# A change to a kernel

A Trainium2 kernel in raw Bass. Each change is traced through the code before it is run; then its result is given, and at the end why.

## The inputs

From the reference program:

~~~python
D_MODEL = 1024
BATCH = 1
SEQ = 512
DEPTH = 2
GRID_W = 64
CTX_LEN = 256
HEAD_DIM = 64
MIX_WIDTH = D_MODEL
ATT_WIDTH = MIX_WIDTH // 2
RET_WIDTH = MIX_WIDTH // 4
FOURIER_WIDTH = MIX_WIDTH - ATT_WIDTH - RET_WIDTH
ATT_Q_HEADS = ATT_WIDTH // HEAD_DIM
ATT_KV_HEADS = ATT_Q_HEADS // 4
ATT_GROUP = ATT_Q_HEADS // ATT_KV_HEADS
KV_WIDTH = ATT_KV_HEADS * HEAD_DIM
WINDOW = 128
BLOCK = 128
RET_HEADS = RET_WIDTH // HEAD_DIM
RET_CHUNK = 128
FOURIER_GROUPS = 4
FOURIER_DIM = FOURIER_WIDTH // FOURIER_GROUPS
PROJ_SIZES = (ATT_WIDTH, KV_WIDTH, KV_WIDTH, RET_WIDTH, RET_WIDTH, RET_WIDTH, RET_WIDTH, RET_WIDTH, FOURIER_WIDTH)
PROJ_WIDTH = ATT_WIDTH + 2 * KV_WIDTH + 5 * RET_WIDTH + FOURIER_WIDTH
D_FF = 4 * D_MODEL
N_MOD = 6
ROPE_BASE = 10000.0
EPS = 1e-6
NEG_INF = -1e30
kernel_name = 'hybrid_parallel_heads_dit_block'
_drawn_inputs = setup_inputs
def setup_inputs(seed: int = 0) -> dict:
    key = jax.random.key(seed)
    ks = jax.random.split(key, 20)
    f32 = jnp.float32
    def nrm(k, shape, scale):
        return jax.random.normal(k, shape, f32) * scale
    base_logit = jnp.asarray(np.log(2.0 ** (5 + np.arange(RET_HEADS)) - 1.0), f32)
    return {
        'x': nrm(ks[0], (BATCH, SEQ, D_MODEL), 1.0),
        'c': nrm(ks[1], (BATCH, D_MODEL), 1.0),
        'ctx': nrm(ks[2], (BATCH, CTX_LEN, D_MODEL), 1.0),
        'c_ctx': nrm(ks[3], (D_MODEL,), 1.0),
        'w_mod': nrm(ks[4], (DEPTH, D_MODEL, N_MOD * D_MODEL), 0.5 * D_MODEL ** -0.5),
        'b_mod': nrm(ks[5], (DEPTH, N_MOD * D_MODEL), 0.01),
        'norm1_g': 1.0 + nrm(ks[6], (DEPTH, D_MODEL), 0.01),
        'norm2_g': 1.0 + nrm(ks[7], (DEPTH, D_MODEL), 0.01),
        'w_in': nrm(ks[8], (DEPTH, D_MODEL, PROJ_WIDTH), D_MODEL ** -0.5),
        'w_out': nrm(ks[9], (DEPTH, MIX_WIDTH, D_MODEL), MIX_WIDTH ** -0.5),
        'q_norm_g': 1.0 + nrm(ks[10], (DEPTH, HEAD_DIM), 0.01),
        'k_norm_g': 1.0 + nrm(ks[11], (DEPTH, HEAD_DIM), 0.01),
        'attn_sink': nrm(ks[12], (DEPTH, ATT_Q_HEADS), 0.5),
        'ret_decay_logit': base_logit[None, None, :] + nrm(ks[13], (DEPTH, 2, RET_HEADS), 0.1),
        'ret_gn_g': 1.0 + nrm(ks[14], (DEPTH, RET_WIDTH), 0.01),
        'fourier_w': nrm(ks[15], (DEPTH, FOURIER_GROUPS, FOURIER_DIM, FOURIER_DIM), FOURIER_DIM ** -0.5),
        'w_ff1': nrm(ks[16], (DEPTH, D_MODEL, D_FF), D_MODEL ** -0.5),
        'w_ff2': nrm(ks[17], (DEPTH, D_FF, D_MODEL), D_FF ** -0.5),
    }
def setup_inputs(seed=0):
    import zlib
    import numpy as np
    out = dict(_drawn_inputs(seed))
    spreads = {}
    factors = {'norm1_g': 8.0,
     'norm2_g': 8.0,
     'q_norm_g': 8.0,
     'k_norm_g': 8.0,
     'attn_sink': 8.0,
     'ret_gn_g': 8.0}
    for name, (base, spread) in spreads.items():
        noise = np.random.default_rng([zlib.crc32(name.encode()), seed]).standard_normal(out[name].shape)
        drawn = base * np.exp(spread * noise) if base else spread * noise
        out[name] = jnp.asarray(drawn.astype(out[name].dtype))
    for name, factor in factors.items():
        out[name] = (out[name] * factor).astype(out[name].dtype)
    return out
~~~

## The kernel

This version passes the check below. Parts that the changes do not touch are left out, as marked.

~~~python
import concourse.bass as bass
from concourse import mybir
from contextlib import ExitStack
P = 128
D, DEPTH, LAT, CTX = 1024, 2, 512, 256
KT = D // P
NT, NL = (LAT + CTX) // P, LAT // P
COLS = LAT + CTX
HD = 64
PROJ = 2304
GROUPS = [(0, 512), (512, 512), (1024, 512), (1536, 512), (2048, 256)]
DFF = 4096
# ... lines 13 to 15 left out
UP, UO, UF = 18, 8, 64
UL = UP + UO + UF
NMOD = 48
MCH = 512
# ... lines 20 to 28 left out
    for g, (_, n) in enumerate(GROUPS):
# ... lines 30 to 34 left out
def build(nc, a):
# ... lines 36 to 38 left out
    def sb(name, shape, dt=fp32):
        return stack.enter_context(nc.sbuf_tensor(name, shape, dt))
    def overlay(*plans):
        got = []
        for n, plan in enumerate(plans):
            inner = ExitStack()
            target = stack if n == len(plans) - 1 else inner
            got.append([target.enter_context(nc.sbuf_tensor(*p)) for p in plan])
            inner.close()
        return got
    X = sb("X", [P, KT, COLS])
    (rs,), (Ahi, Alo) = overlay(
        [("ret_scratch", [P, 18, 512], fp32)],
        [("Ahi", [P, KT, COLS], f32r), ("Alo", [P, KT, COLS], f32r)])
    (Xin, rows, maskf, modst), (Zs, Zc), (SD,), (Pb, PTs, AO, _, qs, kh, kl), (Hhi, Hlo, tmpt), (Pq, Pk, Pr, Pg, Pu) = overlay(
# ... lines 54 to 57 left out
        [("Pb", [P, 2, 640], fp32), ("PTs", [P, 2, 640], fp32), ("AO", [P, 512], fp32), ("skip_Pk", [P, NT, 512], fp32),
         ("qs", [P, 2, 2, 4, P], f32r), ("kh", [P, 2, COLS], f32r), ("kl", [P, 2, COLS], f32r)],
        [("Hhi", [P, 2, CHUNK, COLS], f32r), ("Hlo", [P, 2, CHUNK, COLS], f32r), ("tmpt", [P, 1536], fp32)],
# ... lines 61 to 68 stand in the diff
        [("qT", [P, 4, COLS], fp32), ("kT", [P, COLS], fp32), ("rqT", [P, 2, COLS], fp32), ("rkT", [P, 2, COLS], fp32)])
    raw = sb("raw", [P, 2, UE])
    modraw = sb("modraw", [P, 2, UE])
# ... lines 72 to 78 stand in the diff
    ropeg = sb("ropeg", [P, NL, 4, HD])
    decay = sb("decay", [P, 2, 4, P])
    WCS = sb("WCS", [P, 2, 2, P])
    bmodT = sb("bmodT", [P, DEPTH, NMOD])
    parT = sb("parT", [P, 48])
    csil = sb("csil", [P, KT, 2])
    modT = sb("modT", [P, DEPTH, NMOD, 2])
    gs = sb("gs", [P, DEPTH, 2, KT, 2])
# ... lines 87 to 90 left out
    dlog = sb("dlog", [P, DEPTH, 8])
    lgt = sb("lgt", [P, 4, 16])
# ... lines 93 to 105 left out
    epst = sb("epst", [P, 1])
    def pb(name, n):
        return stack.enter_context(nc.psum_tensor(name, [P, n], fp32))
    psA, psB, psS = pb("psA", 1024), pb("psB", 1024), pb("psS", 1024)
    pair = [psA, psB]
# ... lines 111 to 121 stand in the diff
    mod_in = [stack.enter_context(nc.semaphore(f"mod_in{i}")) for i in range(2)]
    modst_in = [stack.enter_context(nc.semaphore(f"modst_in{i}")) for i in range(NST)]
    evac_index, n = {}, 0
    for l in range(DEPTH):
        for g, t, _ in proj_tiles(l):
            n += 2 if g == 2 else 1
            evac_index[l, g, t] = n
    TT = [NT, NL]
    CW = [COLS, LAT]
    SPLITS = [[(0, 512), (512, 256)], [(0, 512)]]
# ... lines 132 to 138 left out
    TR_FIRST = [0, len(trs[0])]
    WALK = [[4, 5, 0, 1, 2, 3], [5, 4, 3, 2, 1, 0]]
    ITEMS = []
# ... lines 142 to 162 left out
        return rs[:, 14 + 2 * (t % 2) + d, :]
    def kv_at(e):
        bank = (ps6[:, :], ps7[:, :], psS[:, 0:512], psS[:, 512:1024])[e // 2 % 4]
# ... lines 166 to 171 stand in the diff
            return "unit_done", UP * l + j + 1
        j -= UP
        if j < UO:
            return "lin_ready", LT * l + j + 1
# ... lines 176 to 192 left out
    def _(sp):
# ... lines 194 to 206 left out
        def proj_src(l, u):
            g, part = u // 4, u % 4
            c0, n = GROUPS[g]
# ... lines 210 to 247 left out
        for l in range(DEPTH):
            u0 = l * UL
            for u in range(UP):
                dst = (r2 if u < 16 else r4)((u0 + u) % 2)
# ... lines 252 to 266 left out
            uf = u0 + UP + UO
            def half(c, mod):
                for k in range(8):
                    u = uf + 4 + c * 8 + k
                    slot = (uf + k) % 2
# ... lines 272 to 275 left out
                    if mod:
                        slot = (MOD1 + k) % 2
# ... lines 278 to 280 left out
            if l == 0:
                sp.wait_ge(S["lin_ready"], UO)
# ... lines 283 to 289 left out
        for t in range(NL):
            sp.wait_ge(S["out_a"] if t % 2 == 0 else S["out_d"], t // 2 + 1)
            sp.dma_start(a["out"][0, t * P:(t + 1) * P, :], outs[:, t, :]).then_inc(S["stored"], 16)
        sp.wait_ge(S["stored"], 16 * NL)
# ... lines 294 to 308 stand in the diff
                for d in range(2):
                    t = WALK[d][j]
                    e = 2 * j + d
                    if t < NL:
                        pool.wait_ge(S["rk_ready"], l * NL + t + 1)
                    else:
                        pool.wait_ge(S["p_ready"], evac_index[l, 2, t])
                    nc.gpsimd.tensor_tensor(kz_at(e).rearrange("p (h d) -> p h d", h=4), Pr[:, t, 0:256].rearrange("p (h d) -> p h d", h=4),
                                            ZE[:, d, :].unsqueeze(2).to_broadcast([P, 4, HD]), ALU.mult).then_inc(S["kz_ready"], 1)
            def decayed_queries(t):
                if t >= 2:
                    pool.wait_ge(S["ret_ready"], l * NT + t - 1)
                for d in range(2):
                    nc.gpsimd.tensor_tensor(xq_at(t).rearrange("p (d q n) -> p d q n", d=2, q=2)[:, d], rqT[:, :, t * P:(t + 1) * P],
                                            XQ[:, d, :, :], ALU.mult).then_inc(S["xq_ready"], 1)
# ... lines 324 to 328 left out
            for t in range(TT[l]):
                pool.wait_ge(S["p_ready"], evac_index[l, 3, t])
                nc.gpsimd.tensor_tensor(Pg[:, t, :].rearrange("p (d n) -> p d n", d=2), Pg[:, t, :].rearrange("p (d n) -> p d n", d=2),
                                        gng[:, :].unsqueeze(1).to_broadcast([P, 2, 256]), ALU.mult).then_inc(S["gg_ready"], 1)
            for t in range(TT[l]):
                if t + 2 < TT[l]:
                    decayed_queries(t + 2)
# ... lines 336 to 342 stand in the diff
            act.wait_ge(raw_in[slot], round_ * 16 + 16)
            if sem is not None:
                act.wait_ge(S[sem], value)
            nc.scalar.activation(Whi[:, slot, :], raw[:, slot, :], ACT.Copy).then_inc(S["hi_done"], 1)
# ... lines 347 to 351 left out
        def link(ins):
            ins.then_inc(S["act"], 1)
# ... lines 354 to 374 stand in the diff
            for d in range(2):
                dist = tmpt[:, (TMP_DPOS, TMP_DNEG)[d]:(TMP_DPOS, TMP_DNEG)[d] + P]
                for h in range(4):
                    nc.scalar.activation(decay[:, d, HPOS[h], :], dist, ACT.Exp, scale=lgt[:, 3, 4 * d + h:4 * d + h + 1]).then_inc(S["prep_act"], 1)
                nc.scalar.activation(ZE[:, d, :], lg[:, 4 * d:4 * d + 4], ACT.Exp, scale=tmpt[:, TMP_IDX + d:TMP_IDX + d + 1]).then_inc(S["prep_act"], 1)
                for q in range(2):
                    nc.scalar.activation(XQ[:, d, q, :], tmpt[:, TMP_XI + d * P:TMP_XI + (d + 1) * P], ACT.Exp, scale=lgp[:, d, q:q + 1]).then_inc(S["prep_act"], 1)
            nc.scalar.activation(CD[:, :, :], lgp[:, :, :], ACT.Exp, scale=float(P)).then_inc(S["prep_act"], 1)
        act.wait_ge(S["pool_init"], 3)
        act.wait_ge(S["par_ready"], 2)
        nc.scalar.activation(csil[:, :, :], parT[:, 32:48].rearrange("p (s k) -> p k s", s=2), ACT.Silu).then_inc(S["csil_ready"], 1)
        for m in range(KT):
            act.wait_ge(S["xT_ready"], m + 1)
            nc.scalar.activation(X[:, m, :], pair[m % 2][:, 0:COLS], ACT.Copy).then_inc(S["x_ready"], 1)
            if m:
                stat_squares(0, m - 1, COLS, S["x_ready"], m)
        stat_squares(0, KT - 1, COLS, S["x_ready"], KT)
        hi_static(0)
        hi_static(1)
# ... lines 394 to 407 stand in the diff
                        sem, value = proj_signal(l, g, t)
                        act.wait_ge(S[sem], value)
                        dst, src = PG[g][:, t, 0:w], tokbank[t][:, 0:w]
                        if g == 0:
                            dst = dst.rearrange("p (j a d) -> p a j d", j=4, a=2)
                            src = src.rearrange("p (a j d) -> p a j d", a=2, j=4)
                        if g == 2:
                            nc.scalar.activation(dst[:, 0:256], src[:, 0:256], ACT.Copy, scale=HD ** -0.5).then_inc(S["p_ready"], 1)
                            nc.scalar.activation(dst[:, 256:512], src[:, 256:512], ACT.Copy).then_inc(S["p_ready"], 1)
# ... lines 417 to 422 stand in the diff
            for j, (kind, i) in enumerate(trs[l]):
                act.wait_ge(S["tr_ready"], TR_FIRST[l] + j + 1)
                src = pair[(TR_FIRST[l] + j) % 2]
                if kind == "q":
                    dst, src = qT[:, :, i * P:(i + 1) * P], src[:, 0:512].rearrange("p (a b) -> p a b", a=4)
                elif kind == "k":
                    dst, src = kT[:, :], src[:, 0:COLS]
                else:
                    dst, src = (rqT if kind == "rq" else rkT)[:, i, 0:CW[l]], src[:, 0:CW[l]]
                nc.scalar.activation(dst, src, ACT.Copy).then_inc(S["tr_evac"], 1)
            act.wait_ge(S["mod_used"], DFT_FIRST[l] + NL)
            nc.scalar.activation(Zs[:, 0, :, :].rearrange("p a b -> p (a b)"), psA[:, :], ACT.Copy).then_inc(S["za_evac"], 1)
            if l == 0:
                act.wait_ge(S["mod_used"], DFT_FIRST[0] + NL + 1)
                nc.scalar.activation(Zc[:, :, :, :].rearrange("p a b c -> p (a b c)"), psS[:, :], ACT.Copy).then_inc(S["zc_evac"], 1)
# ... lines 438 to 468 left out
            for s in range(n_items + 5):
# ... lines 470 to 476 left out
                if s < n_items:
                    it = ITEM_FIRST[l] + s
                    _, b, h, k = ITEMS[it]
                    if k == 2 and b + 1 < TT[l]:
                        query_hi(b + 1)
                    ks, _, _ = band(b)
# ... lines 483 to 487 left out
                    nc.scalar.activation(Pb[:, it % 2, 0:w], pair[it % 2][:, 0:w], ACT.Exp, bias=nm[:, q, h:h + 1],
                                         scale=HD ** -0.5, accum_out=den[:, q, h:h + 1]).then_inc(S["s_exp"], 1)
# ... lines 490 to 530 left out
    def _(dve):
        V = nc.vector
        counts = {}
        def link(ins, sem="dve"):
            counts[sem] = counts.get(sem, 0) + 1
            ins.then_inc(S[sem], 1)
            dve.wait_ge(S[sem], counts[sem])
        def bc(ap, axis, shape):
            return ap.unsqueeze(axis).to_broadcast(shape)
        def mod_unit(w, wd, part, src, acc):
            step = 0
            for kk in range(2):
                for s in range(2):
# ... lines 544 to 550 left out
                    if new:
                        ins = V.tensor_scalar(acc[:, s, :], src[:, kk * MCH:(kk + 1) * MCH], col, None, ALU.mult)
                    else:
                        ins = V.scalar_tensor_tensor(out=acc[:, s, :], in0=src[:, kk * MCH:(kk + 1) * MCH], scalar=col,
                                                     in1=acc[:, s, :], op0=ALU.mult, op1=ALU.add)
                    step += 1
                    ins.then_inc(S["mod_step"] if step < 4 else S["mod_used"], 1)
        def mod_reduce(l, chunk, g):
            dve.wait_ge(S["modp_ready"], g + 1)
            for s, ps in ((0, ps6), (1, ps7)):
                V.tensor_reduce(modT[:, l, bass.ds(chunk * 4, 4), s], ps[:, :].rearrange("p (t k) -> p t k", t=4),
                                axis=AX, op=ALU.add).then_inc(S["mod_red"], 1)
            dve.wait_ge(S["mod_red"], g * 2 + 2)
            V.tensor_tensor(modT[:, l, bass.ds(chunk * 4, 4), :], modT[:, l, bass.ds(chunk * 4, 4), :],
                            bc(bmodT[:, l, bass.ds(chunk * 4, 4)], 2, [P, 4, 2]), ALU.add).then_inc(S["mod_evac"], 1)
        def gain(l, k):
            g = parT[:, 16 * k + 8 * l:16 * k + 8 * l + 8]
            link(V.scalar_tensor_tensor(out=gs[:, l, k, :, :], in0=modT[:, l, 24 * k + 8:24 * k + 16, :], scalar=1.0,
                                        in1=bc(g, 2, [P, 8, 2]), op0=ALU.add, op1=ALU.mult))
# ... lines 570 to 590 stand in the diff
                link(V.tensor_tensor(ropeg[:, :, 2 * i, :], rope[:, :, 0, :], bc(g, 1, [P, NL, HD]), ALU.mult))
                for f in range(2):
                    gsw = g.rearrange("p (r f i) -> p r f i", r=2, f=2)[:, :, 1 - f, :]
                    o = ropeg[:, :, 2 * i + 1, :].rearrange("p t (r f i) -> p t r f i", r=2, f=2)
# ... lines 595 to 613 stand in the diff
                link(V.tensor_copy(WCS[q, :, :, 64 * s:64 * s + 64],
                                   ps7[q, 0:256].rearrange("p (a b c) -> p a b c", a=2, b=2)), "prep_wd")
        dve.wait_ge(S["pool_init"], 3)
# ... lines 617 to 624 left out
        for w in range(16):
            if w % 4 == 0 and w >= 8:
                mod_reduce(0, w // 4 - 2, w // 4 - 2)
            dve.wait_ge(modst_in[w % NST], 16 * (w // NST + 1))
# ... lines 629 to 634 stand in the diff
            dve.wait_ge(S["lin_ready"], value)
            w = CW[l]
            if w > LAT:
                V.scalar_tensor_tensor(out=X[:, m, LAT:w], in0=pair[p][:, LAT:w], scalar=modT[:, l, 8 * chunk + m, 1:2],
                                       in1=X[:, m, LAT:w], op0=ALU.mult, op1=ALU.add)
            V.scalar_tensor_tensor(out=X[:, m, 0:LAT], in0=pair[p][:, 0:LAT], scalar=modT[:, l, 8 * chunk + m, 0:1],
# ... lines 641 to 648 stand in the diff
                link(V.tensor_tensor(scr[:, 1, 0:n].rearrange("p (h d) -> p h d", h=nh), v3, bc(C, 1, [P, nh, HD]), ALU.mult))
                vs = v.rearrange("p (h r f i) -> p h r f i", h=nh, r=r, f=2)
                os = scr[:, 2, 0:n].rearrange("p (h r f i) -> p h r f i", h=nh, r=r, f=2)
# ... lines 652 to 655 left out
                link(V.tensor_tensor(v, scr[:, 1, 0:n], scr[:, 2, 0:n], ALU.add), out_sem)
            def q_squares(t):
                if t < TT[l]:
                    dve.wait_ge(S["p_ready"], evac_index[l, 0, t])
# ... lines 660 to 663 left out
            def k_squares():
# ... lines 665 to 668 left out
                link(V.tensor_scalar(ssq[:, :, :], ssq[:, :, :], 1.0 / HD, EPS, ALU.mult, ALU.add), "qk_var")
            def qk_roots():
                dve.wait_ge(S["qk_sqrt"], l + 1)
                link(V.reciprocal(srt[:, :, :], srt[:, :, :]))
            def qk(t):
                for v, nh, c0, i, sem in ((Pq[:, t, :], 8, 0, 0, "q_ready"), (Pk[:, t, 0:P], 2, 8, 1, "k_ready")):
# ... lines 675 to 680 left out
                    else:
                        link(V.tensor_tensor(v3, v3, bc(qkg[:, i, :], 1, [P, nh, HD]), ALU.mult), sem)
            def rq(t):
                rotate(Pk[:, t, 256:512], 4, rope[:, t, 2, :], rope[:, t, 3, :], 1, "rq_ready")
# ... lines 685 to 697 stand in the diff
                for f, *args in work.get(u, []):
                    f(*args)
            if l == 0:
                mod_reduce(0, 10, 10)
                mod_reduce(0, 11, 11)
                dve.wait_ge(S["mod_evac"], 12)
# ... lines 704 to 706 left out
            dve.wait_ge(S["mod_used"], DFT_FIRST[l] + NL)
            V.tensor_copy(Zs[:, 1, :, :].rearrange("p a b -> p (a b)"), psB[:, :]).then_inc(S["zb_evac"], 1)
            dve.wait_ge(S["y_hi"], 2 * l + 1)
            V.tensor_tensor(Alo[:, 6:8, 0:LAT], psA[:, :].rearrange("p (a b) -> p a b", a=2), Ahi[:, 6:8, 0:LAT], ALU.subtract).then_inc(S["y_lo"], 1)
# ... lines 711 to 778 left out
            for s in range(n_items + 5):
# ... lines 780 to 787 left out
                if s < n_items:
                    it = ITEM_FIRST[l] + s
                    _, b, h, k = ITEMS[it]
# ... lines 791 to 801 left out
                if s >= 12 and (s - 12) % 8 == 0 and (s - 12) // 8 < TT[l]:
                    b = (s - 12) // 8
                    dve.wait_ge(S["aoT_hi"], l * NT + b + 1)
                    V.tensor_tensor(Alo[:, 0:4, b * P:(b + 1) * P], ps7[:, :].rearrange("p (a b) -> p a b", a=4),
# ... lines 806 to 811 stand in the diff
                dve.wait_ge(S["relu_done"], f + 1)
                V.tensor_tensor(Ab[:, k % 2, 0:w], Tb[:, k % 2, 0:w], Tb[:, k % 2, 0:w], ALU.mult).then_inc(S["h_full"], 1)
                dve.wait_ge(S["h_hi"], f + 1)
                V.tensor_tensor(Hlo[:, hpar, k, 0:w], Ab[:, k % 2, 0:w], Hhi[:, hpar, k, 0:w], ALU.subtract).then_inc(S["h_lo"], 1)
# ... lines 816 to 841 left out
                    mod_reduce(1, c * 2 + 1, c * 2 + 13)
            with dve.Fori(0, 3) as cc:
# ... lines 844 to 851 stand in the diff
                gain(1, 1)
        for t in (1, 3):
            dve.wait_ge(S["out_T"], t + 1)
            V.tensor_copy(outs[:, t, :], pair[1][:, :]).then_inc(S["out_d"], 1)
    @blk.tensor
    def _(pe):
        mm = nc.tensor.matmul
        def tr(out, in_, n=P):
            return nc.tensor.transpose(out, in_, ident[0:n, 0:n])
        def mod_sums(w, wd, acc):
            pe.wait_ge(S["mod_used"], w + 1)
            pe.wait_ge(S["mod_step"], wd * 3 + 3)
            for s, ps in ((0, ps6), (1, ps7)):
# ... lines 865 to 875 stand in the diff
                for q in range(2):
                    last = mm(ps7[:, (2 * s + q) * HD:(2 * s + q + 1) * HD], tmpt[:, TMP_C + s * P:TMP_C + (s + 1) * P], fw[:, q, :], start=True, stop=True)
            last.then_inc(S["prep_w"], 1)
        pe.wait_ge(S["consts_in"], 10 * 16)
        tr(ps7[:, 0:96], rows[0:96, 0, :], 96).then_inc(S["rows_T"], 1)
        tr(ps7[:, 96:144], rows[0:48, 1, :], 48).then_inc(S["rows_T"], 1)
# ... lines 882 to 885 left out
        for m in range(KT):
            if m >= 2:
                pe.wait_ge(S["x_ready"], m - 1)
            for t in range(NT):
# ... lines 890 to 906 stand in the diff
                nk = 2 if n == 512 else 4
                part = u % 4
                parts = 4 if n == 512 else 2
                uu = u0 + u
                pe.wait_ge(S["lo_done"], uu + 1)
                here = [(t, w) for gg, t, w in tiles if gg == g]
                for t, w in here:
                    if part == 0 and g > 0:
                        prev = max(gg for gg, tt, _ in tiles if tt == t and gg < g) if any(tt == t and gg < g for gg, tt, _ in tiles) else None
                        if prev is not None:
                            pe.wait_ge(S["p_ready"], evac_index[l, prev, t])
# ... lines 918 to 924 stand in the diff
                            cs = slice(kk * n, (kk + 1) * n)
                        ah, al = Ahi[:, k, t * P:(t + 1) * P], Alo[:, k, t * P:(t + 1) * P]
                        wh, wl = Whi[:, uu % 2, cs], Wlo[:, uu % 2, cs]
                        first, fin = part == 0 and kk == 0, part == parts - 1 and kk == nk - 1
# ... lines 929 to 931 left out
                        last = mm(out, al, wh, start=False, stop=fin)
                    if t == here[-1][0]:
                        last.then_inc(S["unit_done"], 1)
                    elif part == parts - 1:
# ... lines 936 to 943 stand in the diff
            tb = [[0, 0, 0, 0], [NT, NT, NL, NL]][l]
            for j, (kind, i) in enumerate(trs[l]):
                if TR_FIRST[l] + j >= 2:
                    pe.wait_ge(S["tr_evac"], TR_FIRST[l] + j - 1)
                dst = pair[(TR_FIRST[l] + j) % 2]
# ... lines 949 to 956 left out
                else:
                    pe.wait_ge(S["rq_ready"], tb[2] + NL)
# ... lines 959 to 1010 left out
            for s in range(TT[l] + 4):
                if s < TT[l]:
# ... lines 1013 to 1016 left out
                    for h in range(4):
                        q = slice(64 * (h % 2), 64 * (h % 2) + 64)
                        c0 = 512 * (h % 2) + P * (h // 2)
# ... lines 1020 to 1026 left out
                    for d in range(2):
                        for q in range(2):
                            c0 = (t % 2) * 512 + d * 256 + q * P
                            mm(psS[:, c0:c0 + P], xq_at(t)[:, (2 * d + q) * P:(2 * d + q + 1) * P], SD[:, d, WALK[d].index(t), q, :], start=(d == 0 and q == 0), stop=False)
                if 1 <= s < TT[l] + 1:
                    t, r = s - 1, l * NT + s - 1
                    pe.wait_ge(S["md_ready"], 2 * r + 2)
                    for d in range(2):
                        for h in range(4):
                            c0 = (t % 2) * 512 + d * 256 + h * HD
# ... lines 1037 to 1051 left out
            for s in range(n_items + 5):
                if s < n_items:
                    it = ITEM_FIRST[l] + s
                    _, b, h, k = ITEMS[it]
# ... lines 1056 to 1061 left out
                    dst = pair[it % 2]
# ... lines 1063 to 1085 left out
                if 3 <= s < n_items + 3:
                    it = ITEM_FIRST[l] + s - 3
                    _, b, h, k = ITEMS[it]
# ... lines 1089 to 1096 left out
                if s >= 12 and (s - 12) % 8 == 0 and (s - 12) // 8 < TT[l]:
# ... lines 1098 to 1100 left out
                        pe.wait_ge(S["aoT_lo"], l * NT + b)
                    for q in range(4):
# ... lines 1103 to 1114 stand in the diff
                return last
            k8 = [k * P for k in range(KT)]
            for u in range(UO):
                uu = u0 + UP + u
# ... lines 1119 to 1137 stand in the diff
                    m = 2 * k + o
                    g = c * 8 + m
                    if m < 2:
                        pe.wait_ge(S["relu_done"], 32 * l + c * 4 + 7 + m)
                    else:
                        pe.wait_ge(S["resid_done"], 72 * l + 8 + g - 1)
# ... lines 1144 to 1150 stand in the diff
                    uu = uf + 4 + c * 8 + k
                    slot = (uf + k) % 2
                    if k < 4:
                        f = 32 * l + 4 + c * 4 + k
                        pe.wait_ge(S["lo_done"], uu + 1)
# ... lines 1156 to 1162 stand in the diff
                        pe.wait_ge(S["mod_evac"], c * 2 + 12 + (k == 7))
                        j = 3 if k == 4 else 7
                        mod_sums(c * 8 + MOD1 + j, c * 8 + NMOD + j, macc)
            with pe.Fori(0, 3) as cc:
# ... lines 1167 to 1172 stand in the diff
                for o in range(2):
                    m = 2 * k + o
                    pe.wait_ge(S["resid_done"], 72 * l + 8 + 56 + m - 1)
# ... lines 1176 to 1187 stand in the diff
                pe.wait_ge(S["out_a"] if t % 2 == 0 else S["out_d"], t // 2)
            for m in range(KT):
                last = tr(pair[t % 2][:, m * P:(m + 1) * P], X[:, m, t * P:(t + 1) * P])
            last.then_inc(S["out_T"], 1)
# ... lines 1192 to 1249 left out
~~~

## The check

Each version is built for the chip and then run in the instruction-level simulator with its race detector on. The run must end, and the outputs must be finite and agree with the reference within bounds. A version can fail by a data race, a semaphore race, a deadlock, NaN or inf, wrong values, a read of memory that it has not written, or a refusal by the build. The simulator fills memory that was never written with NaN and refuses most reads of bytes that still belong to an earlier tile.

## Change 1, to the kernel above

~~~diff
--- before.py
+++ after.py
@@ -61,8 +61,8 @@
         [("Pq", [P, NT, 512], fp32), ("Pk", [P, NT, 512], fp32), ("Pr", [P, NT, 512], fp32),
          ("Pg", [P, NT, 512], fp32), ("Pu", [P, NT, 256], fp32)])
     PG = [Pq, Pk, Pr, Pg, Pu]
-    (Rt, Tb, Ab, sqb, macc), (outs,), (_, _, scr), (qT, kT, rqT, rkT) = overlay(
-        [("Rt", [P, COLS], fp32), ("Tb", [P, 2, COLS], fp32), ("Ab", [P, 2, COLS], fp32), ("sqb", [P, 2, COLS], fp32),
+    (Tb, Ab, sqb, _, macc), (outs,), (_, _, scr), (qT, kT, rqT, rkT) = overlay(
+        [("Tb", [P, 2, COLS], fp32), ("Ab", [P, 2, COLS], fp32), ("sqb", [P, 2, COLS], fp32), ("skip_scr", [P, COLS], fp32),
          ("macc", [P, 2, 512], fp32)],
         [("outs", [P, NL, D], fp32)],
         [("skip_q", [P, 4, COLS], fp32), ("skip_k", [P, COLS], fp32), ("scr", [P, 3, 512], fp32)],
@@ -72,7 +72,9 @@
     Whi = sb("Whi", [P, 2, UE], f32r)
     Wlo = sb("Wlo", [P, 2, UE], f32r)
     ident = sb("ident", [P, P])
-    ones = sb("ones", [P, P])
+    ones = sb("ones", [P, 1])
+    rstd = sb("rstd", [P, 2, NT])
+    warm = sb("warm", [P, 1])
     identb = sb("identb", [P, P], bf16)
     maskb = sb("maskb", [P, 2, P], bf16)
     rope = sb("rope", [P, NL, 4, HD])
@@ -111,11 +113,11 @@
     ps6, ps7 = pb("ps6", 512), pb("ps7", 512)
     tokbank = [psA[:, 0:512], psA[:, 512:1024], psB[:, 0:512], psB[:, 512:1024], psS[:, 0:512], psS[:, 512:1024]]
     names = """consts_in x_in tmp_in stored rows_T par_ready csil_ready mod_used mod_step modp_ready mod_red mod_evac xT_ready x_ready
-        stat_sq stat_used rt_sqrt dve a_full a_hi a_ready hi_done lo_done unit_done proj_ready p_ready qk_var qk_sqrt
+        stat_sq stat_used stat_done sq_sum rt_sqrt rstd_ready rb_ready dve a_full a_hi a_lo_even a_lo_odd hi_done lo_done unit_done proj_ready p_ready qk_var qk_sqrt
         q_ready k_ready rq_ready rk_ready tr_ready tr_evac za_evac zb_evac zc_evac y_ready y_hi y_lo
         kz_ready kv_ready st_ready sc_ready md_ready sd_zero xq_ready gg_ready ret_ready g_cent g_sq g_gate g_var g_sqrt ro_ready rT_ready rT_hi rT_lo
         kq_hi kq_lo qb_hi qb_lo s_ready s_max s_exp pt_ready pt_evac pv_ready es_in es_out ao_ready aoT_ready aoT_hi aoT_lo
-        lin_ready relu_done h_full h_hi h_lo resid_done prep_lg prep_e prep_act prep_w prep_wd out_T out_a out_d
+        lin_ready relu_done h_full h_hi h_lo resid_done prep_lg prep_e prep_act prep_w prep_wd prep_dm out_T out_a out_d
         act pool_init mask_ready""".split()
     S = {n: stack.enter_context(nc.semaphore(n)) for n in names}
     raw_in = [stack.enter_context(nc.semaphore(f"raw_in{i}")) for i in range(2)]
@@ -166,6 +168,11 @@
         return bank[:, (e % 2) * 256:(e % 2) * 256 + 256]
     NST_E = 2 * (NT - 1)
     Q_TR = [TR_FIRST[l] + TT[l] + 3 for l in range(DEPTH)]
+    def norm_at(j):
+        return (Tb, Ab)[j // 2 % 2][:, j % 2, :]
+    sq_sums = Ab[:, 0, :]
+    def a_lo(n, j):
+        return S[("a_lo_even", "a_lo_odd")[j % 2]], 4 * n + j // 2 + 1
     def unit_through(u):
         l, j = u // UL, u % UL
         if j < UP:
@@ -294,15 +301,28 @@
     @blk.gpsimd
     def _(pool):
         nc.gpsimd.memset(WCS[:, :, :, :], 0.0).then_inc(S["pool_init"], 1)
-        nc.gpsimd.memset(ones[:, :], 1.0 / D).then_inc(S["pool_init"], 1)
+        nc.gpsimd.memset(ones[:, :], 1.0).then_inc(S["pool_init"], 1)
         nc.gpsimd.memset(epst[:, :], EPS).then_inc(S["pool_init"], 1)
         def low_parts(u0, u1):
             with pool.Fori(u0 // 2, u1 // 2) as i:
                 for s in range(2):
                     pool.wait_ge(S["hi_done"], i * 2 + s + 1)
                     nc.gpsimd.tensor_tensor(Wlo[:, s, :], raw[:, s, :], Whi[:, s, :], ALU.subtract).then_inc(S["lo_done"], 1)
-        low_parts(0, UP + 2)
+        def norm(n, cols):
+            l, k = n // 2, n % 2
+            for j in range(1, KT, 2):
+                pool.wait_ge(S["a_hi"], 8 * n + j + 1)
+                x = norm_at(j)
+                sh = modT[:, l, 24 * k + j, :]
+                if cols > LAT:
+                    nc.vector.scalar_tensor_tensor(out=Alo[:, j, LAT:cols], in0=x[:, LAT:cols], scalar=sh[:, 1:2], in1=Ahi[:, j, LAT:cols],
+                                                   op0=ALU.add, op1=ALU.subtract)
+                nc.vector.scalar_tensor_tensor(out=Alo[:, j, 0:LAT], in0=x[:, 0:LAT], scalar=sh[:, 0:1], in1=Ahi[:, j, 0:LAT],
+                                               op0=ALU.add, op1=ALU.subtract).then_inc(S["a_lo_odd"], 1)
+        low_parts(0, 2)
         for l in range(DEPTH):
+            norm(2 * l, COLS)
+            low_parts(l * UL + 2, l * UL + UP + 2)
             pool.wait_ge(S["prep_act"], 15 * (l + 1))
             pool.wait_ge(S["unit_done"], UP * (l + 1))
             for j in range(NT - 1):
@@ -336,7 +356,9 @@
                 pool.wait_ge(S["g_sq"], l * NT + t + 1)
                 pool.wait_ge(S["gg_ready"], l * NT + t + 1)
                 nc.gpsimd.tensor_tensor(cent_at(t), cent_at(t), Pg[:, t, :], ALU.mult).then_inc(S["g_gate"], 1)
-            low_parts(l * UL + UP + 2, min((l + 1) * UL + UP + 2, DEPTH * UL))
+            low_parts(l * UL + UP + 2, l * UL + UP + UO + 2)
+            norm(2 * l + 1, CW[l])
+            low_parts(l * UL + UP + UO + 2, min((l + 1) * UL + 2, DEPTH * UL))
     @blk.scalar
     def _(act):
         def hi(slot, round_, sem, value):
@@ -354,21 +376,29 @@
             act_count[0] += 1
             act.wait_ge(S["act"], act_count[0])
         def stat_squares(n, m, cols, ready, value):
-            s = 8 * n + m
             act.wait_ge(ready, value)
-            if s >= 2:
-                act.wait_ge(S["stat_used"], s - 1)
+            if n == 0 and m >= 2:
+                act.wait_ge(S["stat_used"], m - 1)
+            elif m >= 2:
+                act.wait_ge(S["sq_sum"], 6 * (n - 1) + (1 if m == 2 else m - 2))
+            if m == KT - 1:
+                link(nc.scalar.activation(warm[:, :], epst[:, :], ACT.Sqrt))
             nc.scalar.activation(sqb[:, m % 2, 0:cols], X[:, m, 0:cols], ACT.Square).then_inc(S["stat_sq"], 1)
         def norm(n, cols):
-            act.wait_ge(S["stat_used"], 8 * n + 8)
-            nc.scalar.activation(Rt[:, 0:cols], psS[:, 0:cols], ACT.Sqrt, bias=epst[:, 0:1]).then_inc(S["rt_sqrt"], 1)
+            l, g = n // 2, n % 2
+            act.wait_ge(S["stat_done"], n + 1)
+            nc.scalar.activation(rstd[:, 0, 0:cols // P], psS[:, 0:cols // P], ACT.Sqrt, scale=1.0 / D, bias=epst[:, 0:1]).then_inc(S["rt_sqrt"], 1)
             for k in range(KT):
                 act.wait_ge(S["a_full"], 8 * n + k + 1)
-                nc.scalar.activation(Ahi[:, k, 0:cols], Ab[:, k % 2, 0:cols], ACT.Copy).then_inc(S["a_hi"], 1)
+                sh = modT[:, l, 24 * g + k, :]
+                if cols > LAT:
+                    nc.scalar.activation(Ahi[:, k, LAT:cols], norm_at(k)[:, LAT:cols], ACT.Identity, bias=sh[:, 1:2])
+                nc.scalar.activation(Ahi[:, k, 0:LAT], norm_at(k)[:, 0:LAT], ACT.Identity, bias=sh[:, 0:1]).then_inc(S["a_hi"], 1)
         def prep(l):
             act.wait_ge(S["prep_lg"], 4 * l + 1)
             link(nc.scalar.activation(lgt[:, 1, 0:8], lgt[:, 0, 0:8], ACT.Exp, scale=-1.0))
             nc.scalar.activation(lgt[:, 2, 0:8], lgt[:, 1, 0:8], ACT.Ln, bias=1.0).then_inc(S["prep_e"], 1)
+        def prep_tables(l):
             act.wait_ge(S["prep_lg"], 4 * l + 4)
             act.wait_ge(S["tmp_in"], 96 * (l + 1))
             lg = lgt[:, 3, 0:8]
@@ -394,14 +424,13 @@
         for l in range(DEPTH):
             u0, uf = l * UL, l * UL + UP + UO
             norm(2 * l, COLS)
-            prep(l)
             tiles = proj_tiles(l)
             for u in range(UP):
                 last_of_group = (u % 4 == 3) if u < 16 else (u == 17)
                 if last_of_group:
                     g = u // 4
                     if g == 4:
-                        act.wait_ge(S["prep_wd"], 2 * l + 2)
+                        act.wait_ge(S["prep_dm"], 2 * l + 2)
                     for j, (gg, t, w) in enumerate(tiles):
                         if gg != g:
                             continue
@@ -417,6 +446,10 @@
                         else:
                             nc.scalar.activation(dst, src, ACT.Silu if g == 3 else ACT.Copy).then_inc(S["p_ready"], 1)
                 hi_static(u0 + u + 2)
+                if u == 0:
+                    prep(l)
+                if u == 2:
+                    prep_tables(l)
                 if u == 9:
                     act.wait_ge(S["qk_var"], l + 1)
                     nc.scalar.activation(srt[:, :, :], ssq[:, :, :], ACT.Sqrt).then_inc(S["qk_sqrt"], 1)
@@ -570,21 +603,39 @@
         def norm(l, k, cols):
             n = 2 * l + k
             dve.wait_ge(S["rt_sqrt"], n + 1)
-            link(V.reciprocal(Rt[:, 0:cols], Rt[:, 0:cols]))
+            V.reciprocal(rstd[:, 1, 0:cols // P], rstd[:, 0, 0:cols // P]).then_inc(S["rstd_ready"], 1)
             def low(j):
                 dve.wait_ge(S["a_hi"], 8 * n + j + 1)
-                V.tensor_tensor(Alo[:, j, 0:cols], Ab[:, j % 2, 0:cols], Ahi[:, j, 0:cols], ALU.subtract).then_inc(S["a_ready"], 1)
+                x, sh = norm_at(j), modT[:, l, 24 * k + j, :]
+                if cols > LAT:
+                    V.scalar_tensor_tensor(out=Alo[:, j, LAT:cols], in0=x[:, LAT:cols], scalar=sh[:, 1:2], in1=Ahi[:, j, LAT:cols],
+                                           op0=ALU.add, op1=ALU.subtract)
+                V.scalar_tensor_tensor(out=Alo[:, j, 0:LAT], in0=x[:, 0:LAT], scalar=sh[:, 0:1], in1=Ahi[:, j, 0:LAT],
+                                       op0=ALU.add, op1=ALU.subtract).then_inc(S["a_lo_even"], 1)
+            dve.wait_ge(S["rb_ready"], n + 1)
             for j in range(KT):
-                link(V.tensor_tensor(Tb[:, j % 2, 0:cols], X[:, j, 0:cols], Rt[:, 0:cols], ALU.mult))
+                if j >= 4 and j % 2:
+                    dve.wait_ge(*a_lo(n, j - 4))
+                x = norm_at(j)
                 if cols > LAT:
-                    link(V.tensor_scalar(Ab[:, j % 2, LAT:cols], Tb[:, j % 2, LAT:cols], gs[:, l, k, j, 1:2],
-                                         modT[:, l, 24 * k + j, 1:2], ALU.mult, ALU.add))
-                V.tensor_scalar(Ab[:, j % 2, 0:LAT], Tb[:, j % 2, 0:LAT], gs[:, l, k, j, 0:1],
-                                modT[:, l, 24 * k + j, 0:1], ALU.mult, ALU.add).then_inc(S["a_full"], 1)
-                if j:
+                    V.scalar_tensor_tensor(out=x[:, LAT:cols], in0=X[:, j, LAT:cols], scalar=gs[:, l, k, j, 1:2], in1=ps7[:, 0:cols - LAT],
+                                           op0=ALU.mult, op1=ALU.mult)
+                V.scalar_tensor_tensor(out=x[:, 0:LAT], in0=X[:, j, 0:LAT], scalar=gs[:, l, k, j, 0:1], in1=ps6[:, 0:LAT],
+                                       op0=ALU.mult, op1=ALU.mult).then_inc(S["a_full"], 1)
+                if j % 2:
                     low(j - 1)
-            low(KT - 1)
-        def prep(l):
+        def sq_add(n, m):
+            w = CW[n // 2] if n % 2 else COLS
+            dve.wait_ge(S["stat_sq"], 8 * n + m + 1)
+            if m > 1:
+                dve.wait_ge(S["sq_sum"], 6 * (n - 1) + m - 1)
+            V.tensor_tensor(sq_sums[:, 0:w], sqb[:, 0, 0:w] if m == 1 else sq_sums[:, 0:w], sqb[:, m % 2, 0:w], ALU.add).then_inc(S["sq_sum"], 1)
+        def prep_logit(l):
+            x = dlog[:, l, :]
+            link(V.tensor_scalar(lgt[:, 0, 8:16], x, -1.0, None, ALU.mult))
+            link(V.tensor_tensor(lgt[:, 0, 0:8], x, lgt[:, 0, 8:16], ALU.max), "prep_lg")
+            link(V.tensor_scalar(lgt[:, 3, 8:16], x, 0.0, None, ALU.min))
+        def prep_gains(l):
             dve.wait_ge(S["tmp_in"], 96 * (l + 1))
             for i in range(2):
                 g = qkg[:, i, :]
@@ -595,19 +646,17 @@
                     s = rope[:, :, 1, :].rearrange("p t (r f i) -> p t r f i", r=2, f=2)
                     for r in range(2):
                         link(V.tensor_tensor(o[:, :, r, f, :], s[:, :, r, f, :], bc(gsw[:, r, :], 1, [P, NL, 16]), ALU.mult))
-            x = dlog[:, l, :]
-            link(V.tensor_scalar(lgt[:, 0, 8:16], x, -1.0, None, ALU.mult))
-            link(V.tensor_tensor(lgt[:, 0, 0:8], x, lgt[:, 0, 8:16], ALU.max), "prep_lg")
-            link(V.tensor_scalar(lgt[:, 3, 8:16], x, 0.0, None, ALU.min))
             dve.wait_ge(S["prep_e"], l + 1)
             link(V.tensor_tensor(lgt[:, 3, 0:8], lgt[:, 3, 8:16], lgt[:, 2, 0:8], ALU.subtract), "prep_lg")
             for s in range(2):
                 src = lgt[64 * s:64 * s + 64, 3, 0:8].rearrange("p (d q s) -> p d q s", d=2, s=2)
                 link(V.tensor_copy(lgp[64 * s:64 * s + 64, :, :], src[:, :, :, s]), "prep_lg")
+        def prep_masks(l):
             dve.wait_ge(S["prep_act"], 15 * (l + 1))
             for d in range(2):
                 m = tmpt[:, (TMP_MPOS, TMP_MNEG)[d]:(TMP_MPOS, TMP_MNEG)[d] + P]
-                link(V.tensor_tensor(decay[:, d, :, :], decay[:, d, :, :], bc(m, 1, [P, 4, P]), ALU.mult))
+                link(V.tensor_tensor(decay[:, d, :, :], decay[:, d, :, :], bc(m, 1, [P, 4, P]), ALU.mult), "prep_dm")
+        def fourier_copy(l):
             dve.wait_ge(S["prep_w"], l + 1)
             for s in range(2):
                 q = slice(64 * s, 64 * s + 64)
@@ -629,6 +678,7 @@
             mod_unit(w, w, w % 4, modst[:, w % NST, :], maccs[w // 4 % 2])
         mod_reduce(0, 2, 2)
         mod_reduce(0, 3, 3)
+        fourier_copy(0)
         dve.wait_ge(S["mod_evac"], 4)
         gain(0, 0)
         def resid(l, chunk, m, p, value):
@@ -641,8 +691,8 @@
                                    in1=X[:, m, 0:LAT], op0=ALU.mult, op1=ALU.add).then_inc(S["resid_done"], 1)
         y_n = 0
         for l in range(DEPTH):
+            prep_logit(l)
             norm(l, 0, COLS)
-            prep(l)
             def rotate(v, nh, C, Sn, r, out_sem):
                 n, i = nh * HD, HD // (2 * r)
                 v3 = v.rearrange("p (h d) -> p h d", h=nh)
@@ -685,13 +735,15 @@
             def rk(t):
                 dve.wait_ge(S["p_ready"], evac_index[l, 2, t])
                 rotate(Pr[:, t, 0:256], 4, rope[:, t, 2, :], rope[:, t, 3, :], 1, "rk_ready")
-            work = {6: [(q_squares, t) for t in (0, 1, 2)], 7: [(q_squares, t) for t in (3, 4, 5)], 9: [(k_squares,)],
+            work = {2: [(prep_gains, l)], 5: [(prep_masks, l)], 6: [(q_squares, t) for t in (0, 1, 2)], 7: [(q_squares, t) for t in (3, 4, 5)], 9: [(k_squares,)],
                     11: [(qk_roots,), (qk, 0)], 12: [(qk, 1)], 13: [(qk, 2)], 14: [(qk, 3)], 15: [(qk, 4)],
                     16: [(qk, 5), (rq, 0)], 17: [(rq, 1), (rq, 2), (rq, 3)]}
             for u in range(2, UP):
                 if l == 0:
                     if u % 2 == 0 and u >= 6:
                         mod_reduce(0, u // 2 + 1, u // 2 + 1)
+                    if u == 4:
+                        dve.wait_ge(*a_lo(0, KT - 1))
                     for w in (12 + 2 * u, 13 + 2 * u):
                         dve.wait_ge(mod_in[w % 2], 16 * ((w - 16) // 2 + 1))
                         mod_unit(w, w, w % 4, modraw[:, w % 2, :], maccs[w // 4 % 2])
@@ -806,6 +858,8 @@
                                     Ahi[:, 0:4, b * P:(b + 1) * P], ALU.subtract).then_inc(S["aoT_lo"], 1)
             for m in range(KT):
                 resid(l, 2, m, m % 2, 104 * l + m + 1)
+                if m >= 2:
+                    sq_add(2 * l + 1, m - 1)
             norm(l, 1, CW[l])
             w = CW[l]
             def hidden(f, hpar, k):
@@ -844,8 +898,12 @@
                 half(cc * 2, 0, l == 0)
                 half(cc * 2 + 1, 1, l == 0)
             half(6, 0, False)
+            if l == 0:
+                fourier_copy(1)
             for m in range(KT):
                 resid(l, 5, m, m % 2, lin0 + 88 + m + 1)
+                if l == 0 and m >= 2:
+                    sq_add(2, m - 1)
             if l == 0:
                 dve.wait_ge(S["mod_evac"], 24)
                 gain(1, 0)
@@ -865,11 +923,23 @@
                 for t in range(4):
                     last = tr(ps[:, t * P:(t + 1) * P], acc[:, s, t * P:(t + 1) * P])
             last.then_inc(S["modp_ready"], 1)
-        def stats(n, m, splits):
-            pe.wait_ge(S["stat_sq"], 8 * n + m + 1)
-            for c0, w in splits:
-                last = mm(psS[:, c0:c0 + w], ones[:, :], sqb[:, m % 2, c0:c0 + w], start=(m == 0), stop=(m == KT - 1))
-            last.then_inc(S["stat_used"], 1)
+        def token_sums(n, squares, tiles_, first, last_):
+            for t in range(tiles_):
+                ins = mm(psS[:, t:t + 1], squares[:, t * P:(t + 1) * P], ones[:, :], start=(first and t == 0), stop=(last_ and t == tiles_ - 1))
+            return ins
+        def first_stats(m):
+            pe.wait_ge(S["stat_sq"], m + 1)
+            token_sums(0, sqb[:, m % 2], NT, m == 0, m == KT - 1).then_inc(S["stat_used"] if m < KT - 1 else S["stat_done"], 1)
+        def stats(n, tiles_):
+            pe.wait_ge(S["sq_sum"], 6 * n)
+            token_sums(n, sq_sums, tiles_, True, False)
+            pe.wait_ge(S["stat_sq"], 8 * n + 8)
+            token_sums(n, sqb[:, 1], tiles_, False, True).then_inc(S["stat_done"], 1)
+        def spread(n, tiles_):
+            pe.wait_ge(S["rstd_ready"], n + 1)
+            for t in range(tiles_):
+                last = tr(ps6[:, t * P:(t + 1) * P] if t < NL else ps7[:, (t - NL) * P:(t - NL + 1) * P], rstd[:, 1, t:t + 1].to_broadcast([P, P]))
+            last.then_inc(S["rb_ready"], 1)
         def fourier_weights(l):
             pe.wait_ge(S["tmp_in"], 96 * (l + 1))
             for s in range(2):
@@ -890,17 +960,19 @@
                 last = tr(pair[m % 2][:, t * P:(t + 1) * P], Xin[:, t, m * P:(m + 1) * P])
             last.then_inc(S["xT_ready"], 1)
             if m >= 2:
-                stats(0, m - 2, SPLITS[0])
-        stats(0, KT - 2, SPLITS[0])
-        stats(0, KT - 1, SPLITS[0])
+                first_stats(m - 2)
+        first_stats(KT - 2)
+        first_stats(KT - 1)
         for c in (1, 2, 3):
             pe.wait_ge(S["mod_evac"], c)
             mod_sums(4 * c + 3, 4 * c + 3, maccs[c % 2])
         pe.wait_ge(S["mod_evac"], 4)
+        fourier_weights(0)
         for l in range(DEPTH):
             u0, uf = l * UL, l * UL + UP + UO
             tiles = proj_tiles(l)
-            fourier_weights(l)
+            pe.wait_ge(S["prep_wd"], 2 * l + 2)
+            spread(2 * l, NT)
             for u in range(UP):
                 g = u // 4
                 n = GROUPS[g][1]
@@ -918,7 +990,7 @@
                     for kk in range(nk):
                         k = part * nk + kk
                         if t == 0 and g == 0:
-                            pe.wait_ge(S["a_ready"], 16 * l + k + 1)
+                            pe.wait_ge(*a_lo(2 * l, k))
                         if w < n:
                             cs = slice(kk * n, kk * n + w)
                         else:
@@ -936,8 +1008,6 @@
                         last.then_inc(S["proj_ready"], 1)
                 if l == 0 and u % 2 == 0 and u >= 4 or l == 0 and u == UP - 1:
                     c = u // 2 + 2 if u < UP - 1 else 11
-                    if c == 4:
-                        pe.wait_ge(S["prep_wd"], 2)
                     pe.wait_ge(S["mod_evac"], c)
                     mod_sums(4 * c + 3, 4 * c + 3, maccs[c % 2])
             pe.wait_ge(S["p_ready"], max(v for (ll, _, _), v in evac_index.items() if ll == l))
@@ -1103,12 +1173,10 @@
                         last = tr(ps7[:, q * P:(q + 1) * P], AO[:, q * P:(q + 1) * P])
                     last.then_inc(S["aoT_ready"], 1)
             pe.wait_ge(S["aoT_lo"], l * NT + TT[l])
-            def tile(dst, slot, offs, hi_, lo_, w, waits=None):
+            def tile(dst, slot, offs, hi_, lo_, opens=True, closes=True):
                 for i, off in enumerate(offs):
-                    if waits is not None:
-                        waits(i)
                     wh, wl = Whi[:, slot, off:off + P], Wlo[:, slot, off:off + P]
-                    first, fin = i == 0, i == len(offs) - 1
+                    first, fin = opens and i == 0, closes and i == len(offs) - 1
                     for wt, x, f, e in ((wh, hi_, first, False), (wh, lo_, False, False), (wl, hi_, False, fin)):
                         for c0, cn in SPLITS[l]:
                             last = mm(dst[:, c0:c0 + cn], wt, x[:, i, c0:c0 + cn], start=f, stop=e)
@@ -1119,19 +1187,21 @@
                 pe.wait_ge(S["lo_done"], uu + 1)
                 if u >= 2:
                     pe.wait_ge(S["resid_done"], 72 * l + u - 1)
-                tile(pair[u % 2], uu % 2, k8, Ahi, Alo, CW[l]).then_inc(S["lin_ready"], 1)
-                if u >= 2:
-                    stats(2 * l + 1, u - 2, SPLITS[l])
-            stats(2 * l + 1, 6, SPLITS[l])
-            stats(2 * l + 1, 7, SPLITS[l])
-            def a_wait(n):
-                return lambda k: pe.wait_ge(S["a_ready"], 8 * n + k + 1)
-            for k in range(4):
+                tile(pair[u % 2], uu % 2, k8, Ahi, Alo).then_inc(S["lin_ready"], 1)
+            stats(2 * l + 1, TT[l])
+            spread(2 * l + 1, TT[l])
+            pe.wait_ge(S["lo_done"], uf + 2)
+            for k in range(KT):
+                pe.wait_ge(*a_lo(2 * l + 1, k))
+                for i in range(2):
+                    last = tile(pair[i], (uf + i) % 2, k8[k:k + 1], Ahi[:, k:k + 1], Alo[:, k:k + 1], k == 0, k == KT - 1)
+                    if k == KT - 1:
+                        last.then_inc(S["lin_ready"], 1)
+            for k in (2, 3):
                 uu = uf + k
                 pe.wait_ge(S["lo_done"], uu + 1)
-                if k >= 2:
-                    pe.wait_ge(S["relu_done"], 32 * l + k - 1)
-                tile(pair[k % 2], uu % 2, k8, Ahi, Alo, CW[l], a_wait(2 * l + 1) if k == 0 else None).then_inc(S["lin_ready"], 1)
+                pe.wait_ge(S["relu_done"], 32 * l + k - 1)
+                tile(pair[k % 2], uu % 2, k8, Ahi, Alo).then_inc(S["lin_ready"], 1)
             def ff2(c, par, k, uu, slot):
                 pe.wait_ge(S["lo_done"], uu + 1)
                 for o in range(2):
@@ -1144,7 +1214,7 @@
                     if m == 0:
                         pe.wait_ge(S["h_lo"], 32 * l + c * 4 + 4)
                     offs = [i * 256 + o * P for i in range(CHUNK)]
-                    last = tile(pair[m % 2], slot, offs, Hhi[:, par], Hlo[:, par], CW[l])
+                    last = tile(pair[m % 2], slot, offs, Hhi[:, par], Hlo[:, par])
                     last.then_inc(S["lin_ready"], 1)
             def half(c, par, mod):
                 for k in range(8):
@@ -1156,7 +1226,7 @@
                         pe.wait_ge(S["relu_done"], f - 1)
                         if k < 2:
                             pe.wait_ge(S["resid_done"], 72 * l + 7 + c * 8 + k)
-                        tile(pair[k % 2], slot, k8, Ahi, Alo, CW[l]).then_inc(S["lin_ready"], 1)
+                        tile(pair[k % 2], slot, k8, Ahi, Alo).then_inc(S["lin_ready"], 1)
                     else:
                         ff2(c, par, k - 4, uu, slot)
                     if mod and k in (4, 7):
@@ -1167,6 +1237,9 @@
                 half(cc * 2, 0, l == 0)
                 half(cc * 2 + 1, 1, l == 0)
             half(6, 0, False)
+            if l == 0:
+                pe.wait_ge(S["mod_evac"], 24)
+                fourier_weights(1)
             for k in range(4):
                 uu = uf + 60 + k
                 pe.wait_ge(S["lo_done"], uu + 1)
@@ -1176,12 +1249,9 @@
                     if m == 0:
                         pe.wait_ge(S["h_lo"], 32 * l + 32)
                     offs = [i * 256 + o * P for i in range(CHUNK)]
-                    tile(pair[m % 2], uu % 2, offs, Hhi[:, 1], Hlo[:, 1], CW[l]).then_inc(S["lin_ready"], 1)
-                    if l == 0 and m >= 2:
-                        stats(2, m - 2, SPLITS[0])
+                    tile(pair[m % 2], uu % 2, offs, Hhi[:, 1], Hlo[:, 1]).then_inc(S["lin_ready"], 1)
             if l == 0:
-                stats(2, 6, SPLITS[0])
-                stats(2, 7, SPLITS[0])
+                stats(2, NT)
         pe.wait_ge(S["resid_done"], 144)
         for t in range(NL):
             if t >= 2:
~~~

### Trace

1. Hunks in order.
- Overlay: drops `Rt`, moves `Tb`, `Ab`, `sqb` down by 768 columns, adds `skip_scr`. The plan's total is the same.
- `ones` shrinks to `[P, 1]`; `rstd` `[P, 2, NT]` and `warm` `[P, 1]` are new.
- Semaphores: `stat_done`, `sq_sum`, `rstd_ready`, `rb_ready`, `a_lo_even`, `a_lo_odd`, `prep_dm` are new; `a_ready` goes.
- Helpers `norm_at`, `sq_sums`, `a_lo`.
- Pool: `ones` set to 1.0, a `norm` for odd `j`, `low_parts` ranges cut anew.
- Scalar: `stat_squares`, `norm`, split `prep`, wait on `prep_dm`.
- Vector: `norm` with PSUM inputs, `sq_add`, split prep, `fourier_copy` moved.
- Tensor: `token_sums`, `first_stats`, `stats`, `spread`, moved `fourier_weights`, `tile` with `opens`/`closes`, first two FFN units interleaved.

2. Overlay. `Tb` is columns 0..1535, `Ab` 1536..3071, `sqb` 3072..4607, `skip_scr` 4608..5375, `macc` from 5376. `scr` starts at 5 × 768 = 3840, so `sqb` now shares bytes with `kT` (3072..3839) and with the first 768 columns of `scr`. Is `kT` still read when `sqb` is written? For n = 1 the squares follow the residual, which follows `lin_ready`, which the tensor queue reaches after `aoT_lo` has counted every attention block. That closes it. Space shrinks: `ones` loses 508 bytes per partition, `rstd` and `warm` add 52.

3. Sums of squares. `token_sums` gives `mm(psS[:, t:t + 1], squares[:, t * P:(t + 1) * P], ones[:, :], ...)`: K = 128, M = 128 tokens, N = 1. Does the one `start` at t = 0 cover six columns? The Trainium skill's PSUM page says that a first matmul clears the bits of its whole 2 KiB bank, and that a later matmul without the flag overwrites where the bit is clear. Columns 1..5 therefore overwrite in the first round and add after that. Only t = 0 of the first round starts, so no partial sum is lost.

4. Counts of `sq_sum`. For n ≥ 1, `sq_add` runs m = 1..6: six increments, and `stats` waits for `6 * n`. At n = 1 that is 6, at n = 2 it is 12, at n = 3 it is 18. Writing `sqb` at m = 2 waits for 6(n−1)+1, after m = 1 has read both slots; m = 3 also waits for 1; m = 7 waits for 5, when m = 5 has read slot 1. The tensor engine takes m = 7 from `sqb[:, 1]` after `stat_sq` 8n+8. These agree.

5. `spread`. `rstd[:, 1, t:t + 1].to_broadcast([P, P])` transposed gives row p, column n = rstd of token n, in ps6 for t < 4 and ps7 for t = 4, 5 (256 columns). Vector reads `ps6[:, 0:LAT]` and `ps7[:, 0:cols - LAT]` as the single PSUM input beside `X`, which is legal. Is ps7 free for l = 0? `fourier_weights(0)` writes it after `mod_evac` 4, the vector copy signals `prep_wd`, and `pe.wait_ge(S["prep_wd"], 2 * l + 2)` comes before `spread`. Closed.

6. Slots of `norm_at`: j = 0 Tb0, 1 Tb1, 2 Ab0, 3 Ab1, 4 Tb0. At j = 4 the slot's earlier readers are the scalar `a_hi` and `low(0)`; `low(0)` was issued after j = 1 with a wait for `a_hi`. At j = 5 the line `dve.wait_ge(*a_lo(n, j - 4))` asks for `a_lo_odd` ≥ 4n + 1. At n = 0 that is 1. The protocol is sound provided that some engine raises `a_lo_odd` after the pool's waits.

7. Who raises `a_lo_odd`? The only increment stands in the function under `@blk.gpsimd`:
`pool.wait_ge(S["a_hi"], 8 * n + j + 1)` and then `nc.vector.scalar_tensor_tensor(out=Alo[:, j, 0:LAT], ...).then_inc(S["a_lo_odd"], 1)`.
The wait belongs to the pool. The instruction is the vector engine's. Apart from its `LAT:cols` counterpart just above it, also on `nc.vector`, every other compute instruction printed in this block is `nc.gpsimd...`. Is the method perhaps only an alias? The vector block has `V = nc.vector`, so `nc.vector` is the vector engine, and nothing binds it to the pool.

8. What does the vector engine then execute? The Trainium skill's architecture page says that each engine has its own instruction stream and program counter and synchronizes only through semaphores. The block function under `@blk.gpsimd` builds the pool's stream, with the pool's own `Fori` loop just before it (`low_parts(0, 2)`). The vector engine runs the stream built under its own function, and that stream contains no instruction for odd `j` raising `a_lo_odd`. The pool passes its waits and has nothing of its own between them.

9. Run on that reading, n = 0. Vector does j = 0, j = 1, `low(0)`, j = 2, j = 3, `low(2)`, j = 4, then at j = 5 waits for `a_lo_odd` ≥ 1, which stays 0. Scalar `norm` waits for `a_full` 6, which never comes. The tensor engine at u = 0, t = 0, k = 1 waits on `a_lo(0, 1)`, the same 1. The pool waits for `a_hi` 6 at j = 5. All four stop.

10. The other reading: if the builder put these into the vector stream where they are traced, the gpsimd function being traced first, all odd low parts would precede the vector's own body. They would read `Tb` and `Ahi` with no vector wait before them, before either is written, and the fault would be an unordered or unwritten read. A refusal of a foreign engine in the block is also possible. No reading orders the odd low parts behind `a_hi`, since no `dve.wait_ge` stands before them.

11. Remaining places. The `low_parts` cuts: 0–2, 2–20, 20–28, 28–92, 92–110, 110–118, 118–180, all even and contiguous. `uf + 2` = 28 matches units 26 and 27 for the interleaved tiles. `prep_dm` gets two increments per layer and the wait is `2 * l + 2`. `rt_sqrt` and `rstd_ready` rise once per norm. `fourier_weights(1)` waits for `tmp_in` 192, whose load lines are left out; nothing can be concluded there.

12. Forecast. The statistics, the spread and the slot counts hold. The fault is the vector instruction inside the pool's stream: its waits sit on one engine and its work on another. The most likely first symptom is that `a_lo_odd` never rises and four engines wait for ever in the first norm; an unordered read or a refusal are the alternatives.

Verdict before the run: it deadlocks (chance of passing: 7 in 100).

### Result

The version deadlocked.

~~~text
DeadlockException: Deadlock detected!
simulate(): machine quiescent with 58 timeline(s) still parked — deadlock:
  core 0 I-112: parked on SemWait { wait: SyncWait { sync_type: semaphore, id: 107, ant_name: Some("mod_used"), wait_mode: sem_ge_imm, wait_value: Some(17), wait_reg: None }, receive_overhead_ns: 0 }
  core 0 I-2867: parked on SemWait { wait: SyncWait { sync_type: semaphore, id: 125, ant_name: Some("a_lo_odd"), wait_mode: sem_ge_imm, wait_value: Some(1), wait_reg: None }, receive_overhead_ns: 7 }
  core 0 I-5953: parked on SemWait { wait: SyncWait { sync_type: semaphore, id: 125, ant_name: Some("a_lo_odd"), wait_mode: sem_ge_imm, wait_value: Some(1), wait_reg: None }, receive_overhead_ns: 29 }
[cut]
~~~

## Trying a fix

Steps 7 to 9 found it. I-2867 and I-5953 both wait for `a_lo_odd` ≥ 1, as step 9 predicts. I-112's `mod_used` 17 likely follows: vector adds that unit after its norm. The cut hides the rest. Pool must issue odd lows itself, using its already printed `tensor_tensor`.

~~~diff
--- before.py
+++ after.py
@@ -119,5 +119,5 @@
         kq_hi kq_lo qb_hi qb_lo s_ready s_max s_exp pt_ready pt_evac pv_ready es_in es_out ao_ready aoT_ready aoT_hi aoT_lo
         lin_ready relu_done h_full h_hi h_lo resid_done prep_lg prep_e prep_act prep_w prep_wd prep_dm out_T out_a out_d
-        act pool_init mask_ready""".split()
+        act pool_init mask_ready lo_shift""".split()
     S = {n: stack.enter_context(nc.semaphore(n)) for n in names}
     raw_in = [stack.enter_context(nc.semaphore(f"raw_in{i}")) for i in range(2)]
@@ -315,9 +315,10 @@
                 x = norm_at(j)
                 sh = modT[:, l, 24 * k + j, :]
-                if cols > LAT:
-                    nc.vector.scalar_tensor_tensor(out=Alo[:, j, LAT:cols], in0=x[:, LAT:cols], scalar=sh[:, 1:2], in1=Ahi[:, j, LAT:cols],
-                                                   op0=ALU.add, op1=ALU.subtract)
-                nc.vector.scalar_tensor_tensor(out=Alo[:, j, 0:LAT], in0=x[:, 0:LAT], scalar=sh[:, 0:1], in1=Ahi[:, j, 0:LAT],
-                                               op0=ALU.add, op1=ALU.subtract).then_inc(S["a_lo_odd"], 1)
+                for c0, c1, s in ((LAT, cols, 1), (0, LAT, 0)):
+                    if c0 < c1:
+                        nc.gpsimd.tensor_tensor(x[:, c0:c1], x[:, c0:c1], sh[:, s:s + 1].to_broadcast([P, c1 - c0]),
+                                                ALU.add).then_inc(S["lo_shift"], 1)
+                pool.wait_ge(S["lo_shift"], 8 * n + (j // 2 + 1) * (2 if cols > LAT else 1))
+                nc.gpsimd.tensor_tensor(Alo[:, j, 0:cols], x[:, 0:cols], Ahi[:, j, 0:cols], ALU.subtract).then_inc(S["a_lo_odd"], 1)
         low_parts(0, 2)
         for l in range(DEPTH):
~~~

The pool now waits for `a_hi`, adds the shift into `x` in place, waits for its own adds and raises `a_lo_odd` once per odd `j`. Scalar has finished with `x` by then, and vector reuses the slot only after `a_lo_odd`. `lo_shift` rises 8 times in each of norms 0 to 2 and 4 times in norm 3, as the wait counts. The later stages never ran, so a hidden fault there remains the main risk. Chance of passing: 76 in 100.

The patched version passed the check.

The passing run confirms that the missing pool-side increment was the fault; it does not test the new lines one by one, and the patched version was not run on a chip. The patch cures the fault: the pool now does the work behind its own `a_hi` wait. It keeps the split into even and odd low parts and gives up the fused add and subtract for the odd parts, and it adds one semaphore.

## Why change 1 failed

The deciding rule comes from the code together with the message: an instruction for one engine, written inside another engine's block function, was not run in that engine's stream here. Before the change, vector's own function held the wait for `a_hi`, the subtraction and its increment of `a_ready`.

A chip would hang too if built the same way: the Trainium skill's architecture page gives each engine its own stream, synchronized only by semaphores.

The trace in hindsight. The forecast was right. Steps 7 to 9 decided it: work on `nc.vector`, waits on the pool, and a first `a_lo_odd` wait that nothing meets.

Step 8's claim about which stream receives the instruction was a guess about the builder. Step 10 kept two alternatives open, and the message closes both: the build did not refuse, and an odd low part run early in the vector stream would have raised `a_lo_odd` to at least 1, so a wait for 1 would not park. Step 2 leans on left-out calls of `stat_squares`; step 11 leaves the `tmp_in` loads open. The patched version keeps both pieces and passes.

To carry over. When raw Bass work moves from one engine's block to another, check that each instruction's `nc.` engine is the engine of the enclosing block function, and that every new semaphore's increment sits on an instruction that the engine of its own block will run.
